# A change to a kernel

A Trainium2 kernel in Tile. Each change is traced through the code before it is run; then its result is given, and at the end why.

## The inputs

From the reference program:

~~~python
D_MODEL = 2048
BATCH = 1
SEQ = 512
DEPTH = 1
HEAD_DIM = 64
A_Q_HEADS = 12
A_KV_HEADS = 4
A_GROUP = A_Q_HEADS // A_KV_HEADS
WINDOW = 128
BLOCK = 128
B_HEADS = 12
C_HEADS = 4
C_HEAD_DIM = 128
MEM_TOKENS = 256
N_BRANCHES = 3
A_WIDTH = A_Q_HEADS * HEAD_DIM
A_KV_WIDTH = A_KV_HEADS * HEAD_DIM
B_WIDTH = B_HEADS * HEAD_DIM
C_WIDTH = C_HEADS * C_HEAD_DIM
EPS = 1e-6
NEG = -1e30
IN_SIZES = (A_WIDTH, A_KV_WIDTH, A_KV_WIDTH, A_WIDTH,
            B_WIDTH, B_WIDTH, B_WIDTH, B_WIDTH, B_HEADS,
            C_WIDTH, C_WIDTH,
            N_BRANCHES * D_MODEL)
IN_WIDTH = sum(IN_SIZES)
IN_OFFSETS = tuple(int(o) for o in np.cumsum(IN_SIZES)[:-1])
kernel_name = "hybrid_swa_fox_memory_gated_block"
_drawn_inputs = setup_inputs
def setup_inputs(seed: int = 0) -> dict:
    key = jax.random.key(seed)
    ks = jax.random.split(key, 20)
    f32 = jnp.float32
    nrm = lambda k, shape: jax.random.normal(k, shape, f32)
    return {
        "x": nrm(ks[0], (BATCH, SEQ, D_MODEL)),
        "mem": nrm(ks[1], (BATCH, MEM_TOKENS, D_MODEL)),
        "norm_gain": 1.0 + 0.02 * nrm(ks[2], (DEPTH, D_MODEL)),
        "mem_norm_gain": 1.0 + 0.02 * nrm(ks[3], (DEPTH, D_MODEL)),
        "w_in": nrm(ks[4], (DEPTH, D_MODEL, IN_WIDTH)) * D_MODEL ** -0.5,
        "b_forget": 3.0 + 0.5 * nrm(ks[5], (DEPTH, B_HEADS)),
        "q_gain_a": 1.0 + 0.02 * nrm(ks[6], (DEPTH, HEAD_DIM)),
        "k_gain_a": 1.0 + 0.02 * nrm(ks[7], (DEPTH, HEAD_DIM)),
        "sinks_a": 0.5 * nrm(ks[8], (DEPTH, A_Q_HEADS)),
        "q_gain_b": 1.0 + 0.02 * nrm(ks[9], (DEPTH, HEAD_DIM)),
        "k_gain_b": 1.0 + 0.02 * nrm(ks[10], (DEPTH, HEAD_DIM)),
        "q_gain_c": 1.0 + 0.02 * nrm(ks[11], (DEPTH, C_HEAD_DIM)),
        "k_gain_c": 1.0 + 0.02 * nrm(ks[12], (DEPTH, C_HEAD_DIM)),
        "w_mem_kv": nrm(ks[13], (DEPTH, D_MODEL, 2 * C_WIDTH)) * D_MODEL ** -0.5,
        "w_branch_a": nrm(ks[14], (DEPTH, A_WIDTH, D_MODEL)) * A_WIDTH ** -0.5,
        "w_branch_b": nrm(ks[15], (DEPTH, B_WIDTH, D_MODEL)) * B_WIDTH ** -0.5,
        "w_branch_c": nrm(ks[16], (DEPTH, C_WIDTH, D_MODEL)) * C_WIDTH ** -0.5,
        "w_out": nrm(ks[17], (DEPTH, D_MODEL, D_MODEL)) * D_MODEL ** -0.5,
    }
def setup_inputs(seed=0):
    import zlib
    import numpy as np
    out = dict(_drawn_inputs(seed))
    spreads = {}
    factors = {'norm_gain': 8.0,
     'mem_norm_gain': 8.0,
     'b_forget': 2.972,
     'q_gain_a': 8.0,
     'k_gain_a': 8.0,
     'sinks_a': 200.0,
     'q_gain_b': 8.0,
     'k_gain_b': 8.0,
     'q_gain_c': 8.0,
     'k_gain_c': 8.0}
    for name, (base, spread) in spreads.items():
        noise = np.random.default_rng([zlib.crc32(name.encode()), seed]).standard_normal(out[name].shape)
        drawn = base * np.exp(spread * noise) if base else spread * noise
        out[name] = __import__('jax').numpy.asarray(drawn.astype(out[name].dtype))
    for name, factor in factors.items():
        out[name] = (out[name] * factor).astype(out[name].dtype)
    return out
~~~

## The kernel

This version passes the check below. Parts that the changes do not touch are left out, as marked.

~~~python
import heapq
import itertools
from contextlib import ExitStack
import numpy as np
import concourse.bass as bass
import concourse.tile as tile
from concourse import mybir
from concourse._compat import with_exitstack
from concourse.masks import make_identity
F32 = mybir.dt.float32
F32R = mybir.dt.float32r
AF = mybir.ActivationFunctionType
# ... lines 13 to 15 left out
P = 128
D = 2048
S = 512
M = 256
KT = D // P
NT = S // P
EPS = 1e-6
# ... lines 23 to 26 left out
UK = 2
# ... lines 28 to 35 left out
def tile_hybrid_block(ctx, tc, xT, x, memT, mem, ng, mng, w_in, b_forget, gqa, gka, sinks, gqb, gkb, gqc, gkc,
                      w_mem, w_a, w_b, w_c, w_out, relm, out):
    nc = tc.nc
    ve, ac, po, pe, sy = nc.vector, nc.scalar, nc.gpsimd, nc.tensor, nc.sync
    cp = ctx.enter_context(tc.tile_pool(name="cp", bufs=1))
    yp = ctx.enter_context(tc.tile_pool(name="yp", bufs=1))
    wp = ctx.enter_context(tc.tile_pool(name="wp", bufs=2))
# ... lines 43 to 49 left out
    ah = [cp.tile([P, UK, S], F32R, name=f"ah{i}", tag=f"ah{i}") for i in range(KT // UK)]
    al = [cp.tile([P, UK, S], F32R, name=f"al{i}", tag=f"al{i}") for i in range(KT // UK)]
    def place(n, name, dtype=F32):
        return yp.tile([P, 2, S], dtype, tag=f"ys{n}", name=name)
    ys = {}
    def ysv(br, i):
        if (br, i // 2) not in ys:
            ys[br, i // 2] = place({"B": 0, "A": 3, "C": 6}[br] + i // 2, f"ys{br}{i // 2}")
        return ys[br, i // 2][:, i % 2, :]
    rstdb = cp.tile([P, S], F32, name="rstdb")
    relt = cp.tile([P, 256], F32, name="relt")
    ngt = cp.tile([P, KT], F32, name="ngt")
    mngt = cp.tile([P, KT], F32, name="mngt")
    ac.dma_start(out=ngt, in_=ng)
    gains = {}
    mhalf = cp.tile([P, 8], F32, name="mhalf")
# ... lines 66 to 86 stand in the diff
    rstd, rstd2, mrstd = rstds[:, 0:NT], rstds[:, NT:2 * NT], rstds[:, 2 * NT:2 * NT + 2]
    cq = cp.tile([P, NT, 12], F32, name="cq")
    cdram = nc.dram_tensor("c_rows", (12, S), F32, kind="Internal").ap()
    ysd = {n: nc.dram_tensor(f"ys_{n}", (k * P, S), F32, kind="Internal").ap() for n, k in (("A", 6), ("B", 6), ("C", 4))}
    gdr = [nc.dram_tensor(f"gates_{i}", (S, D), F32, kind="Internal").ap() for i in range(3)]
    yad = nc.dram_tensor("y_alpha", (D // 2, 1024), F32, kind="Internal").ap()
    xad = nc.dram_tensor("x_alpha", (D // 2, 1024), F32, kind="Internal").ap()
    xbd = nc.dram_tensor("x_beta", (D // 2, 768), F32, kind="Internal").ap()
    cnt = [0]
    agenda, seq = [], itertools.count()
    clock = [0.0]
    def at_slot(t, f):
        heapq.heappush(agenda, (t, next(seq), f))
    def later(dt, f):
        at_slot(clock[0] + dt, f)
    def tick():
        clock[0] += 0.5
        while agenda and agenda[0][0] <= clock[0]:
# ... lines 105 to 116 left out
    class Chain:
        def __init__(self, base, steps):
            self.base = base
            self.steps = list(steps)
            chains.append(self)
        def advance(self):
            while self.steps and self.base + self.steps[0][0] <= clock[0]:
                o, takes, f = self.steps[0]
                if any(free[n] < takes.count(n) for n in takes):
                    self.base = clock[0] + 0.5 - o
# ... lines 127 to 129 left out
                self.steps.pop(0)
                f()
            if not self.steps:
                chains.remove(self)
                chain_end[0] = clock[0]
    def w_tile(which, dtype=F32R):
        return wp.tile([P, 2, 512], dtype, tag=f"w{which}", name=f"w{which}{cnt[0]}")
    def weights(r0, segs, rows):
# ... lines 138 to 140 left out
        for w, c0, cn in segs:
            if rows:
                src = w[r0:r0 + 2 * P, c0:c0 + cn].rearrange("(k p) n -> p k n", p=P)
            else:
                src = w[r0:r0 + P, c0:c0 + 2 * cn].rearrange("p (k n) -> p k n", n=cn)
            sy.dma_start(out=raw[:, :, n:n + cn], in_=src)
            n += cn
        return raw, n
    def w_split(raw, n):
        h, l = w_tile("b"), w_tile("c")
        res = []
        for i in range(2):
            hi, lo = h[:, i, :], l[:, i, :]
            ac.copy(hi[:, :n], raw[:, i, :n])
# ... lines 155 to 164 left out
    class Stream:
# ... lines 166 to 170 left out
        def add(self, name, segs, kind, act, nkt, evac, pre=None):
            banks = {}
            nu = nkt if kind == "mem" else nkt // UK
            for u in range(nu):
                self.units.append((name, segs, kind, act, evac, pre, u, nu, banks))
        def fetch(self, i):
            while self.fetched <= min(i, len(self.units) - 1):
                name, segs, kind, act, evac, pre, u, nu, banks = self.units[self.fetched]
                self.raw[self.fetched] = weights(u * P if kind == "mem" else u * UK * P, segs, kind != "mem")
                self.fetched += 1
        def load(self, i):
            while self.next_load <= min(i, len(self.units) - 1):
                j = self.next_load
                name, segs, kind, act, evac, pre, u, nu, banks = self.units[j]
                if pre is not None and kind != "mem":
                    pre(u)
                if j == 0:
                    self.loaded[j] = first_unit(segs)
                    self.fetched = 1
                else:
                    self.fetch(j)
                    self.loaded[j] = w_split(*self.raw.pop(j))
                    if kind == "mem":
                        pre(u)
                self.next_load += 1
        def run(self, i):
            self.load(i + 1)
            if i >= 8:
                self.fetch(i + 2)
            name, segs, kind, act, evac, pre, u, nu, banks = self.units[i]
            ws = self.loaded.pop(i)
            xh, xl = act(u)
            last = u == nu - 1
            if kind == "mem":
                work = [(2 * c + t, c, 0, t) for c in range(2) for t in range(2)]
            elif last:
                work = [(b, k, k, b) for b in range(4) for k in range(UK)]
            else:
                work = [(b, k, k, b) for k in range(UK) for b in range(4)]
            todo = {}
            for b, w, k, t in work:
                todo[b] = todo.get(b, 0) + 3
                if u == 0 and b not in banks:
                    banks[b] = bank(2 + b // 2, f"{name}_{b}")
            fresh = set(banks) if u == 0 else set()
            seqs = []
            for b, w, k, t in work:
                hi, lo, n = ws[w]
                c = slice(t * P, (t + 1) * P)
                if kind == "chan":
                    pb = banks[b]
                    ops = [(hi[:, c], xh[:, k, :]), (hi[:, c], xl[:, k, :]), (lo[:, c], xh[:, k, :])]
                else:
                    pb = banks[b][:, :n]
                    ops = [(xh[:, k, c], hi[:, :n]), (xh[:, k, c], lo[:, :n]), (xl[:, k, c], hi[:, :n])]
                seqs.append([(b, pb, a, m) for a, m in ops])
            if i == 0:
                seqs = [[q[o] for q in seqs[4 * k:4 * k + 4]] for k in range(UK) for o in range(3)]
            done = 0
            for ops in seqs:
                for b, pb, a, m in ops:
                    todo[b] -= 1
                    pe.matmul(pb, a, m, start=b in fresh, stop=last and not todo[b])
                    fresh.discard(b)
                    done += 1
                    if last and not todo[b]:
                        evac(b, banks[b])
                    if done % 3 == 0:
                        tick()
    st = Stream()
    def act_x(u):
        return ah[u], al[u]
    tok = tc.tile_pool(name="tok", bufs=1)
# ... lines 244 to 250 stand in the diff
        return lambda: ve.scalar_tensor_tensor(out=al[u][:, k, :], in0=t[:, k, :], scalar=g, in1=f32(ah[u][:, k, :]),
                                               op0=ALU.mult, op1=ALU.subtract)
    def first_unit(segs):
        (w, c0, n), = segs
        raw, h, l = w_tile("a", F32), w_tile("b"), w_tile("c")
        t = earlyp.tile([P, UK, S], F32, tag="xraw", bufs=3, name="xraw0")
        res = []
        for k in range(UK):
            sy.dma_start(out=t[:, k, :], in_=xT[k * P:(k + 1) * P, :])
            sy.dma_start(out=raw[:, k, :n], in_=w[k * P:(k + 1) * P, c0:c0 + n])
        for k in range(UK):
            hi, lo = h[:, k, :], l[:, k, :]
            low = x_part(0, t, k)
            ve.tensor_copy(hi[:, :n], raw[:, k, :n])
# ... lines 265 to 271 stand in the diff
            return
        t = earlyp.tile([P, UK, S], F32, tag="xraw", bufs=3, name=f"xraw{u}")
# ... lines 274 to 295 stand in the diff
        rb = sbank("rstd_rows")
        for t in range(NT):
            pe.matmul(rb[:, t * P:(t + 1) * P], bb[:, t, :], ident, start=(t == 0), stop=(t == NT - 1))
        ve.tensor_copy(rstdb, rb)
    def power(out_ap, v, n):
# ... lines 301 to 318 stand in the diff
        n = nh * hd
        r = cp.tile([P, 3, 8], F32, tag="nr", bufs=4, name=f"nr_{name}")
        ss, v, rs = (r[:, i, :nh] for i in range(3))
        tv = t.rearrange("p (h d) -> p h d", d=hd)
        def square():
            j = tokp.tile([P, 512], F32, tag="sc", bufs=2, name=f"sq_{name}")
            ac.activation(j[:, :n], t, AF.Square)
            later(1, lambda: mean(j))
        def mean(j):
            ve.tensor_reduce(ss, j[:, :n].rearrange("p (h d) -> p h d", d=hd), axis=AX.X, op=ALU.add)
            ve.tensor_scalar(v, ss, 1.0 / hd if bare is None else rstd2[:, bare:bare + 1], EPS, op0=ALU.mult, op1=ALU.add)
            power(rs, v, nh)
        def scale():
            if bare is not None:
                ve.tensor_scalar(rs, rs, rstd[:, bare:bare + 1], None, op0=ALU.mult)
            ve.tensor_tensor(tv, tv, rs.unsqueeze(2).to_broadcast([P, nh, hd]), op=ALU.mult)
        later(wait, square)
        later(wait + 3, scale)
    toks = {}
    klt, kcnt = [], [0]
    def evac_qk(key, tag, n, hd, bufs, scale=rstd, nt=NT, after=None, wait=0.5):
        nh = n // hd
        state = {}
        def f(b, pb, c0=0):
            if after is not None:
                after(b, pb)
            if b == 0:
                state["t"] = tokp.tile([P, nt, n], F32, tag=tag, bufs=bufs, name=f"t_{key}")
            t = state["t"]
            if scale is None:
                ac.copy(t[:, b, :], pb[:, c0:c0 + n])
            else:
                ac.activation(t[:, b, :], pb[:, c0:c0 + n], AF.Copy, scale=scale[:, b:b + 1])
            normalise(t[:, b, :], nh, hd, f"{key}{b}", wait, b if scale is None else None)
            if b == nt - 1:
                toks[key] = t
        return f
    def evac_v(key, nh):
        state = {}
        def f(b, pb, c0=0):
            if b == 0:
                state["v"] = tokp.tile([P, NT, nh, P], F32R, tag="V", bufs=1, name=f"V_{key}")
            v = state["v"]
            n = nh * 64
            src = pb[:, c0:c0 + n].rearrange("p (h d) -> p h d", d=64)
            ac.activation(v[:, b, :, 0:64], src, AF.Copy, scale=rstd[:, b:b + 1])
            ve.scalar_tensor_tensor(out=v[:, b, :, 64:128], in0=src, scalar=rstd[:, b:b + 1],
                                    in1=f32(v[:, b, :, 0:64]), op0=ALU.mult, op1=ALU.subtract)
            if b == NT - 1:
                toks[key] = v
        return f
    fl = cp.tile([P, NT, 12], F32, name="fl")
    def evac_f(b, pb):
        ve.scalar_tensor_tensor(out=fl[:, b, :], in0=pb[:, 384:396], scalar=rstd[:, b:b + 1], in1=bfor,
                                op0=ALU.mult, op1=ALU.add)
        if b == NT - 1:
            later(5, forget)
    def forget():
        def T(n):
            return earlyp.tile([P, NT * 12], F32, name=f"f_{n}")
        xv = fl.rearrange("p t h -> p (t h)")
        a, e, d, r, s, z, q, lf = (T(n) for n in "aedrszql")
        ops = [lambda: ve.scalar_tensor_tensor(out=a, in0=xv, scalar=-1.0, in1=xv, op0=ALU.mult, op1=ALU.max),
               lambda: ac.activation(e, a, AF.Exp, scale=-1.0),
# ... lines 383 to 387 left out
               lambda: ve.tensor_scalar(q, z, 1.0 / 15, None, op0=ALU.mult)]
        for c in (13, 11, 9, 7, 5, 3):
            ops.append(lambda c=c: ve.scalar_tensor_tensor(out=q, in0=q, scalar=1.0 / c, in1=z, op0=ALU.add, op1=ALU.mult))
        ops += [lambda: ve.scalar_tensor_tensor(out=q, in0=q, scalar=1.0, in1=s, op0=ALU.add, op1=ALU.mult),
                lambda: ve.tensor_scalar(d, xv, 0.0, None, op0=ALU.min),
                lambda: ve.scalar_tensor_tensor(out=lf, in0=q, scalar=-2.0, in1=d, op0=ALU.mult, op1=ALU.add)]
        for n, f in enumerate(ops):
# ... lines 395 to 397 left out
    def forget_rows(lfv):
# ... lines 399 to 401 left out
        for t in range(NT):
            pe.transpose(tp[:12, t * P:(t + 1) * P], lfv[:, t, :], ident)
        rows = earlyp.tile([12, S], F32, name="f_rows")
        ve.tensor_copy(rows, tp[:12, :])
        zero = earlyp.tile([12, S], F32, name="f_zero")
        po.memset(zero, 0.0)
        cr = earlyp.tile([12, S], F32, name="f_cum")
        ve.tensor_tensor_scan(cr, rows, zero, 0.0, op0=ALU.add, op1=ALU.add)
        sy.dma_start(out=cdram, in_=cr)
        later(5, lambda: forget_cols(cr))
    def forget_cols(cr):
        free["T"] -= 1
        later(1, lambda: release("T"))
        tq = tbank("f_tq")
        for t in range(NT):
            pe.transpose(tq[:, t * 12:(t + 1) * 12], cr[:, t * P:(t + 1) * P], ident[:12, :12])
        ve.tensor_copy(cq.rearrange("p t h -> p (t h)"), tq[:, :48])
    class Attn:
        pass
    at = Attn()
    def tbank(name):
        return bank(0, name)
    def sbank(name):
        return bank(1, name)
# ... lines 426 to 432 left out
    def q_stack(tb, half, g, name, n=S):
        q = at.p.tile([P, S], F32R, tag="Q", bufs=3, name=name)
        r = slice(half * 64, half * 64 + 64)
        ac.activation(q[0:64, :], tb[r, :], AF.Copy, scale=g[r, :])
        later(1, lambda: ve.scalar_tensor_tensor(out=q[64:128, :], in0=tb[r, :], scalar=g[r, :], in1=f32(q[0:64, :]),
                                                 op0=ALU.mult, op1=ALU.subtract))
        return q
    def k_stack(tb, half, g, name):
        kh = at.p.tile([P, S], F32R, tag="KH", bufs=3, name=name)
# ... lines 442 to 444 left out
        ac.activation(kh[0:64, :], tb[r, :], AF.Copy, scale=g[r, :])
        later(1, lambda: ve.scalar_tensor_tensor(out=kl[0:64, :], in0=tb[r, :], scalar=g[r, :], in1=f32(kh[0:64, :]),
                                                 op0=ALU.mult, op1=ALU.subtract))
        ac.activation(kh[64:128, :], tb[r, :], AF.Copy, scale=g[r, :])
        return kh, kl
    def split(dst_hi, dst_lo, src):
        ac.copy(dst_hi, src)
        def low():
            ve.tensor_tensor(dst_lo, src, f32(dst_hi), op=ALU.subtract)
            release("T")
        later(0.5, low)
    def pv_out(av, dst, half, name):
        def copy():
            tmp = tokp.tile([P, 512], F32, tag="sc", bufs=2, name=name)
            ac.copy(tmp[0:64, :], av[64:128, :])
# ... lines 460 to 468 left out
    def scaled(p, den, i):
        ve.reciprocal(den[:, 4 + i:5 + i], den[:, i:i + 1])
        po.tensor_scalar(p, p, den[:, 4 + i:5 + i], None, op0=ALU.mult)
    def head_B(h, kv):
        s = {}
        def s1(i):
# ... lines 475 to 482 left out
            sb = sbank(f"sB{h}_{i}")
# ... lines 484 to 486 left out
            ve.tensor_tensor_reduce(out=pi, in0=sb[:, :n], in1=bi[:, :n], scale=-1.0, scalar=3.0e38,
                                    op0=ALU.add, op1=ALU.min, accum_out=nm)
            release("bias")
            later(0.5, lambda: ac.activation(pi, pi, AF.Exp, bias=nm, scale=-1.0, accum_out=den[:, i:i + 1]))
# ... lines 491 to 493 left out
            bi = at.p.tile([P, S], F32, tag="bias", bufs=2, name=f"biB{h}_{i}")
# ... lines 495 to 524 left out
        steps = [(o[2], ["bias"], lambda: sb(0)), (o[3], ["bias"], lambda: sb(1)), (o[4], ["P"], lambda: s1(0)),
                 (o[5], [], lambda: s1(1)), (o[6], ["bias"], lambda: sb(2)), (o[7], ["bias"], lambda: sb(3)),
# ... lines 527 to 531 left out
    def head_A(h, kv):
        s = {}
        def s1(pr):
            q, kh, kl, v, hv = kv()
            if pr == 0:
                bi = s["bi"] = at.p.tile([P, S], F32, tag="bias", bufs=2, name=f"biA{h}")
                po.tensor_scalar(bi[:, :256], relt, -float(slopes[h]), None, op0=ALU.mult)
                p = at.p.tile([P, 1280], F32, tag="P", bufs=2, name=f"pA{h}")
                s["den"] = cp.tile([P, 16], F32, tag="den", bufs=2, name=f"denA{h}")
                s["p"] = p[:, :1028].rearrange("p (i k) -> p i k", k=257)
                ve.tensor_copy(s["p"][:, :, 256:257], nsink[:, h:h + 1].unsqueeze(1).to_broadcast([P, NT, 1]))
            bi, den, pv = s["bi"], s["den"], s["p"]
            sb = sbank(f"sA{h}_{pr}").rearrange("p (i k) -> p i k", k=256)
# ... lines 545 to 547 left out
            for i in (2 * pr, 2 * pr + 1):
                c = P if i == 0 else 0
                nm = den[:, 8 + i:9 + i]
                ve.tensor_tensor_reduce(out=pv[:, i, c:256], in0=sb[:, i % 2, c:], in1=bi[:, c:256], scale=-1.0,
                                        scalar=nsink[:, h:h + 1], op0=ALU.add, op1=ALU.min, accum_out=nm)
                later(0.5, lambda i=i, c=c, nm=nm: ac.activation(
                    pv[:, i, c:257], pv[:, i, c:257], AF.Exp, bias=nm, scale=-1.0, accum_out=den[:, i:i + 1]))
                later(2, lambda i=i, c=c: scaled(pv[:, i, c:256], den, i))
        def s2(g):
# ... lines 557 to 562 left out
            for j in (2 * g, 2 * g + 1):
                pe.transpose(tb[:, c:c + P], pv[:, j, 128:256], ident)
                c += P
                if j < NT - 1:
# ... lines 567 to 570 left out
        def s3():
            q, kh, kl, v, hv = kv()
            av = avbank(f"avA{h}")
            for j in (0, 2, 1, 3):
                n = 256 if j < 3 else 128
                for w, t in enumerate((s["hi"], s["lo"])):
# ... lines 577 to 584 left out
    def head_C(h, kv):
        s = {}
        def s1(pr):
            qh, ql, kh, kl, vh, vl = kv()
            if pr == 0:
                p = at.p.tile([P, 1280], F32, tag="P", bufs=2, name=f"pC{h}")
# ... lines 591 to 593 left out
            sb = sbank(f"sC{h}_{pr}").rearrange("p (i k) -> p i k", k=M)
# ... lines 595 to 602 left out
            for i in (2 * pr, 2 * pr + 1):
                later(0.5, lambda i=i: ac.activation(pv[:, i, :], sb[:, i % 2, :], AF.Exp, bias=nm[:, i % 2:i % 2 + 1],
                                                     scale=1.0, accum_out=den[:, i:i + 1]))
                later(2, lambda i=i: scaled(pv[:, i, :], den, i))
        def s2(j):
# ... lines 608 to 612 left out
            for i in range(NT):
                pe.transpose(tb[:, i * P:(i + 1) * P], pv[:, i, j * P:(j + 1) * P], ident)
            split(s["hi"][:, j * S:(j + 1) * S], s["lo"][:, j * S:(j + 1) * S], tb)
        def s3():
# ... lines 617 to 620 left out
            for j in range(2):
                ph, pl = s["hi"][:, j * S:(j + 1) * S], s["lo"][:, j * S:(j + 1) * S]
# ... lines 623 to 626 left out
            later(1, lambda: ac.copy(y, av))
# ... lines 628 to 633 left out
    def plan(bases, heads):
        t0 = clock[0]
        for base, steps in zip(bases, heads, strict=True):
            Chain(t0 + base, steps)
    def heads_B(part):
        cache = {}
        def prep(pr, which):
            if which == "q":
                cb = at.p.tile([P, 2, S], F32, tag="cb", bufs=2, name=f"cb{part}{pr}")
                for e in range(2):
                    h = part * 6 + 2 * pr + e
                    sy.dma_start(out=cb[:, e, :], in_=cdram[h:h + 1, :].partition_broadcast(P))
                cache[pr, "c"] = cb
            src = toks[f"{which}B{part}"]
            tb = heads_T(src, pr * P, NT, f"t{which}B{part}{pr}")
            f, g = (q_stack, "qb") if which == "q" else (k_stack, "kb")
            cache[pr, which] = [f(tb, e, gains[g], f"{which}B{part}{pr}{e}") for e in range(2)]
            later(1, lambda: release("T"))
        def mk(hl):
            def kv():
                q, k = cache[hl // 2, "q"][hl % 2], cache[hl // 2, "k"][hl % 2]
                return q, k[0], k[1], toks[f"vB{part}"], hl, cache[hl // 2, "c"][:, hl % 2, :]
            pre = [(STEPS_B[0], ["T", "Q", "Q", "cb"], lambda: prep(hl // 2, "q")),
                   (STEPS_B[1], ["T", "KH", "KH", "KL", "KL"], lambda: prep(hl // 2, "k"))] if hl % 2 == 0 else []
            return pre + head_B(part * 6 + hl, kv)
        return [mk(hl) for hl in range(6)]
    def heads_A():
        qc_, kc_ = {}, {}
        def prep_q(h):
            part, pr = h // 6, (h % 6) // 2
            tq = heads_T(toks[f"qA{part}"], pr * P, NT, f"tqA{h}")
            qc_[h // 2] = [q_stack(tq, e, gains["qa"], f"qA{h}{e}") for e in range(2)]
            later(1, lambda: release("T"))
        def prep_k(g):
            tk = heads_T(toks["kA"], (g // 2) * P, NT, f"tkA{g}")
            kc_[g] = k_stack(tk, g % 2, gains["ka"], f"kA{g}")
# ... lines 670 to 678 left out
    def heads_C():
        cache = {}
        def prep_q(h):
            tq = heads_T(toks[f"qC{h // 2}"], (h % 2) * P, NT, f"tqC{h}")
            qh = at.p.tile([P, S], F32R, tag="Q", bufs=3, name=f"qhC{h}")
            ql = at.p.tile([P, S], F32R, tag="Q", bufs=3, name=f"qlC{h}")
            ac.activation(qh, tq, AF.Copy, scale=gains["qc"])
            later(1, lambda: ve.scalar_tensor_tensor(out=ql, in0=tq, scalar=gains["qc"], in1=f32(qh),
                                                     op0=ALU.mult, op1=ALU.subtract))
            cache["q", h] = (qh, ql)
            later(1, lambda: release("T"))
        def prep_k(h):
            tk = heads_T(toks["mk"], h * P, 2, f"tkC{h}")
            kh = at.p.tile([P, S], F32R, tag="KH", bufs=3, name=f"khC{h}")
            kl = at.p.tile([P, S], F32R, tag="KH", bufs=3, name=f"klC{h}")
            ac.activation(kh[:, :M], tk[:, :M], AF.Copy, scale=gains["kc"])
            later(1, lambda: ve.scalar_tensor_tensor(out=kl[:, :M], in0=tk[:, :M], scalar=gains["kc"],
                                                     in1=f32(kh[:, :M]), op0=ALU.mult, op1=ALU.subtract))
            cache["k", h] = (kh[:, :M], kl[:, :M])
            later(1, lambda: release("T"))
        def mk(h):
            def kv():
                return cache["q", h] + cache["k", h] + toks["mv"]
            return [(STEPS_C[0], ["T", "Q", "Q"], lambda: prep_q(h)), (STEPS_C[1], ["T", "KH", "KH"], lambda: prep_k(h))] + head_C(h, kv)
        return [mk(h) for h in range(4)]
    def two(f, g, split_at):
        def e(b, pb):
            f(b, pb, 0)
            g(b, pb, split_at)
        return e
# ... lines 709 to 715 stand in the diff
        st.add(f"vB{part}", [(w_in, VB + c, 384)], "tok", act_x, KT, evac_v(f"vB{part}", 6))
    b_chunks(0)
    n_p1 = len(st.units)
    b_chunks(1)
    n_p2 = len(st.units)
    for part in range(2):
        st.add(f"qA{part}", [(w_in, QA + part * 384, 384)], "tok", act_x, KT, evac_qk(f"qA{part}", "tq", 384, 64, 2))
    st.add("kvA", [(w_in, KA, 512)], "tok", act_x, KT, two(evac_qk("kA", "tk", 256, 64, 1), evac_v("vA", 4), 256))
    n_p3 = len(st.units)
    mact = {}
    def load_m(k0):
        if k0 == 0:
            mem_acts(0)
        if k0 % 2 == 1 and k0 + 1 < KT:
            mem_acts((k0 + 1) // 2)
    def mem_acts(u):
        t = tokp.tile([P, 512], F32, tag="sc", bufs=2, name=f"mraw{u}")
        tv = t.rearrange("p (k n) -> p k n", k=UK)
        sy.dma_start(out=tv, in_=memT[u * UK * P:(u + 1) * UK * P, :].rearrange("(k p) n -> p k n", p=P))
        hl = place(6 + u % 2, f"mhl{u}", F32R)
        h, l = (hl[:, i, :].rearrange("p (k n) -> p k n", k=UK) for i in range(2))
        mact[u] = (h, l)
        def part(k):
            g = mngt[:, u * UK + k:u * UK + k + 1]
            ac.activation(h[:, k, :], tv[:, k, :], AF.Copy, scale=g)
            later(0.5, lambda: ve.scalar_tensor_tensor(out=l[:, k, :], in0=tv[:, k, :], scalar=g, in1=f32(h[:, k, :]),
                                                       op0=ALU.mult, op1=ALU.subtract))
        for k in range(UK):
            if u == 0:
                part(k)
            else:
                later(1 + 0.5 * k, lambda k=k: part(k))
    ev_mk = evac_qk("mk", "tkC", 512, 128, 1, scale=mrstd, nt=2, wait=3)
    mvs = {}
    def evac_m(b, pb):
# ... lines 751 to 757 left out
        ac.activation(v[:, 0, t, :], pb, AF.Copy, scale=mrstd[:, t:t + 1])
        ve.scalar_tensor_tensor(out=v[:, 1, t, :], in0=pb, scalar=mrstd[:, t:t + 1], in1=f32(v[:, 0, t, :]),
                                op0=ALU.mult, op1=ALU.subtract)
        if t == 1:
            toks["mv"] = (v[:, 0], v[:, 1])
    ev_c = [evac_qk(f"qC{i}", "tq", 256, 128, 2) for i in range(2)]
    zorder = (("B", 0), ("B", 2), ("B", 4), ("A", 0), ("A", 2), ("A", 4), ("C", 0), ("C", 2))
    zcol = {"A": ZA, "B": ZB, "C": ZC}
    def evac_z(c):
        state, mul = {}, []
        def f(b, pb):
# ... lines 769 to 772 left out
            if e == 0:
                state[b] = (at.p.tile([P, 2, S], F32, tag="cb", bufs=2, name=f"z{br}{i}") if c < 2
                            else place(b // 2, f"z{br}{i}"))
            z = state[b - e]
            ve.tensor_tensor(z[:, e, :], pb, rstdb, op=ALU.mult)
            if e == 0:
                return
            later(1.5 + 1.5 * b if c == 3 else 0.5, lambda: ve.tensor_tensor(y, y, z, op=ALU.mult))
            def last():
                ve.tensor_tensor(y, y, z, op=ALU.mult)
                sy.dma_start(out=ysd[br][i * P:(i + 2) * P, :].rearrange("(k p) n -> p k n", p=P), in_=y)
            mul.append((z, last))
            if b == 3:
                tail = c == 3
                later(8 if tail else 1, lambda: [ac.activation(z, z, AF.Sigmoid) for z, _ in mul])
# ... lines 788 to 794 left out
    st.add("mem", [(w_mem, 0, 512)], "mem", lambda u: tuple(a[:, u % UK:u % UK + 1, :] for a in mact[u // UK]), KT,
# ... lines 796 to 812 left out
    def fetch_x(xs, u, dram):
        sy.dma_start(out=xs, in_=dram[u * 2 * P:(u + 1) * 2 * P, :].rearrange("(k p) n -> p k n", p=P))
    def blocks(xs):
        return xs.rearrange("p k (t n) -> p (k t) n", t=2)
    def parts(hi, lo, src, dt=0.5):
        ac.copy(hi, src)
        later(dt, lambda: ve.tensor_tensor(lo, src, f32(hi), op=ALU.subtract))
# ... lines 820 to 826 left out
        ve.tensor_tensor(out, a, b, op=ALU.add)
    def sub(out, a, b):
        ve.tensor_tensor(out, a, b, op=ALU.subtract)
    def plan_sums(t0):
        def one(u, n):
            xa, xb = (place(i, f"x{i}s{u}").rearrange("p k (t n) -> p (k t) n", t=2) for i in (n, n + 1))
            a, s1, s2, d = (xa[:, i, :] for i in range(4))
            s3, c, s4, b = (xb[:, i, :] for i in range(4))
            rows = [slice((2 * u + k) * P, (2 * u + k + 1) * P) for k in range(2)]
            halves = [slice(0, 256), slice(256, 512)]
            for dst, k, h in ((a, 0, 0), (b, 0, 1), (c, 1, 0), (d, 1, 1)):
                sy.dma_start(out=dst, in_=xT[rows[k], halves[h]])
            def norm(dst, k, h):
                ve.scalar_tensor_tensor(out=dst, in0=dst, scalar=ngt[:, 2 * u + k:2 * u + k + 1],
                                        in1=rstdb[:, halves[h]], op0=ALU.mult, op1=ALU.mult)
            def store():
                r = slice(u * P, (u + 1) * P)
                sy.dma_start(out=xad[r, :].rearrange("p (k n) -> p k n", n=256), in_=xa)
                sy.dma_start(out=xbd[r, :].rearrange("p (k n) -> p k n", n=256), in_=xb[:, 0:3, :])
            steps = [lambda: (norm(a, 0, 0), norm(b, 0, 1)), lambda: (norm(c, 1, 0), norm(d, 1, 1)),
                     lambda: (add(s1, b, d), sub(s2, s1, a)), lambda: (sub(s3, a, b), sub(s4, c, s2)), store]
            for i, f in enumerate(steps):
                later(5.5 + 1.5 * i, f)
        for u in range(NP):
            at_slot(t0 + (0, 9, 18, 27, 44, 72, 100, 128)[u], lambda u=u: one(u, 3 + 2 * (u % 2)))
    class Late:
        def __init__(self):
            self.units = []
            self.done = {"load": 0, "sums": 0, "early": 0, "split": 0}
# ... lines 856 to 859 left out
        def run(self, lo, hi):
            for i in range(lo, hi):
                self.step("load", i + 3)
                self.step("split", i + 1)
                later(0.5, lambda: self.step("sums", i + 2))
                later(2, lambda: self.step("early", i + 2))
                self.units[i].run()
# ... lines 867 to 879 left out
    class Product:
# ... lines 881 to 883 left out
        def load(self):
            w, c, k = self.dram, self.c, 2 * self.u * P
            if self.pre is not None:
                self.pre(self.u)
            self.raw = raw = raw_tile()
            if self.second:
                sy.dma_start(out=raw[:, 0:2, :], in_=w[k + P:k + 2 * P, c:c + 1024].rearrange("p (a n) -> p a n", a=2))
                sy.dma_start(out=raw[:, 2, :], in_=w[k:k + P, c + 512:c + 1024])
            else:
                sy.dma_start(out=raw[:, 0:2, :], in_=w[k:k + P, c:c + 1024].rearrange("p (a n) -> p a n", a=2))
                sy.dma_start(out=raw[:, 2:4, :], in_=w[k + P:k + 2 * P, c:c + 1024].rearrange("p (a n) -> p a n", a=2))
# ... lines 895 to 903 left out
        def half(self, n):
# ... lines 905 to 907 left out
            src = self.raw[:, some[0]:some[-1] + 1:max(some[-1] - some[0], 1), :]
# ... lines 909 to 917 left out
        def run(self):
            u = self.u
            xh, xl = ay[u] if self.second else ax[u]
            count = [0]
            for n, (m, xa, wa) in enumerate(SECOND if self.second else FIRST):
                hi, lo = self.w[wa]
                for t in range(2):
                    if u == 0:
                        self.banks[m, t] = bank(self.tags[n], f"{m}_{wcnt[0]}_{t}")
                    o = self.banks[m, t]
                    c = slice(t * P, (t + 1) * P)
                    for i, (x, w) in enumerate(((xh, hi), (xl, hi), (xh, lo))):
                        mm(count, o, x[:, xa, c], w, start=(u == 0 and i == 0), stop=(u == NP - 1 and i == 2))
                    if u == NP - 1:
                        self.done(m, t, o)
    class Blocks:
        def __init__(self, w, c, tags, finish, resid=None):
# ... lines 935 to 1002 left out
    def plan_x(left):
# ... lines 1004 to 1007 left out
        def beta(u):
# ... lines 1009 to 1011 left out
            sy.dma_start(out=xs, in_=xbd[u * P:(u + 1) * P, :].rearrange("p (k n) -> p k n", n=256))
            later(5, lambda: parts(*y_tiles(u, "x"), xs, 1))
        t0 = left - 32
        for u in range(NP):
            later(max(0, t0 - 16 + 2.5 * u), lambda u=u: beta(u))
            later(t0 - 0.5 + 4 * u, lambda u=u: alpha(u))
        for dt, what, i in ((11, "load", 0), (15, "load", 1), (19, "load", 2), (21, "sums", 0), (23, "sums", 1), (25, "sums", 2),
                            (28, "early", 0)):
            later(t0 + dt, lambda what=what, i=i: late.step(what, i))
        later(left - 2.5, lambda: late.step("split", 0))
        later(left - 0.5, lambda: late.step("early", 1))
    def gates(gi, cpair):
        c = cpair * 1024
        def finish(h, t, r):
            def fin():
                ac.activation(r, r, AF.Sigmoid)
                ac.dma_start(out=gdr[gi][tiles_of(t)[h], c:c + 1024].rearrange("p (a n) -> p a n", a=2), in_=r)
            later(4, fin)
        turn = 3 * (len(late.units) // (2 * NP))
        tags = [(turn + n) % 4 for n in range(4)]
        b = Blocks(w_in, GATE + gi * D + c, (tags, tags), finish)
# ... lines 1033 to 1041 left out
    def plan_ys():
        def one(br, p, q):
            xs = place(3 + q % 2, f"y{br}{p}")
            fetch_x(xs, p, ysd[br])
            def two():
                h = cp.tile([P, UK, S], F32R, tag=f"ah{q}", name=f"ysh{q}")
                l = cp.tile([P, UK, S], F32R, tag=f"al{q}", name=f"ysl{q}")
# ... lines 1049 to 1055 left out
    class Branch:
        def __init__(self, cg, bi, p, banks, g):
            self.cg, self.bi, self.p, self.banks, self.g = cg, bi, p, banks, g
        def load(self):
            br, w, npair, gi, base = BR[self.bi]
            self.raw = raw_tile()
            sy.dma_start(out=self.raw[:, 0:2, :],
                         in_=w[self.p * 2 * P:(self.p + 1) * 2 * P, self.cg * 512:(self.cg + 1) * 512]
                         .rearrange("(k p) n -> p k n", p=P))
# ... lines 1065 to 1068 left out
        def split(self):
# ... lines 1070 to 1072 left out
            if self.p == 0:
                for i in range(2):
                    t = r_tile(f"g{br}")
                    sy.dma_start(out=t, in_=gdr[gi][i * 2 * P:(i + 1) * 2 * P, self.cg * 512:(self.cg + 1) * 512]
                                 .rearrange("(b p) n -> p b n", p=P))
                    self.g[2 * i], self.g[2 * i + 1] = t[:, 0, :], t[:, 1, :]
        def run(self):
            br, w, npair, gi, base = BR[self.bi]
            xh, xl = y_split[base + self.p]
            first, last = self.p == 0, self.p == npair - 1
            if first:
                self.banks["tags"] = tags = ((2, 3), (0, 1))[ucnt[0] % 2]
                for b in range(4):
                    self.banks[b] = bank(tags[b // 2], f"u{br}{self.cg}_{b}")
                ucnt[0] += 1
            count = [0]
            for b in range(4):
                c = slice(b * P, (b + 1) * P)
                for k in range(2):
                    for i, (x, wt) in enumerate(((xh, self.hi), (xl, self.hi), (xh, self.lo))):
                        mm(count, self.banks[b], x[:, k, c], wt[:, k, :], start=(first and k == 0 and i == 0),
                           stop=(last and k == 1 and i == 2))
                if last:
                    self.evac(b)
            if self.cg == 3 and last and self.bi == 0:
                plan_y()
        def evac(self, b):
            o, g = self.banks[b], self.g[b]
            if self.bi == 0:
# ... lines 1102 to 1104 left out
                ve.tensor_tensor(y_acc[b], o, g, op=ALU.mult)
                return
            y = y_acc[b]
            ve.tensor_tensor(g, o, g, op=ALU.mult)
            if self.bi == 1:
                po.tensor_tensor(y, y, g, op=ALU.add)
# ... lines 1111 to 1114 left out
    def plan_y():
        def one(u):
            xs = blocks(place(3 + u % 2, f"ya{u}"))
            sy.dma_start(out=xs, in_=yad[u * P:(u + 1) * P, :].rearrange("p (k n) -> p k n", n=256))
# ... lines 1119 to 1121 left out
    def flip(cg, y, tags):
# ... lines 1123 to 1131 left out
        def out(u, banks):
# ... lines 1133 to 1135 left out
            for dst, j, h in ((b, 0, 1), (d, 1, 1), (a, 0, 0), (c, 1, 0)):
                ac.copy(dst, banks[j][:, h * 256:(h + 1) * 256])
            def sums():
# ... lines 1139 to 1142 left out
                if cg < 3:
                    sy.dma_start(out=yad[u * P:(u + 1) * P, :].rearrange("p (k n) -> p k n", n=256), in_=xa)
# ... lines 1145 to 1150 left out
    for cg in range(4):
        for bi, (br, w, npair, gi, base) in enumerate(BR):
# ... lines 1153 to 1156 left out
    def outputs(cpair, tags):
        c = cpair * 1024
        cols = slice(c, c + 1024)
        def finish(h, t, r):
            (ac if h else sy).dma_start(out=out[tiles_of(t)[h], cols].rearrange("p (a n) -> p a n", a=2), in_=r)
        return Blocks(w_out, c, tags, finish, resid=x)
# ... lines 1163 to 1167 left out
            for t in range(2):
                later(7 + 2 * t, lambda t=t: left.add_resid(0, t))
    left.plan(1, left.second_1)
    left.plan(0, left.first_2, left_resid)
    right.plan(0, right.first_1)
    right.plan(1, right.second_2, lambda u: right.load_resid() if u == 0 else None)
    def run(lo, hi):
        for k in range(lo, hi):
            st.run(k)
    manual = tc.manual_schedule(engines={mybir.EngineType.PE, mybir.EngineType.DVE, mybir.EngineType.Activation, mybir.EngineType.Pool})
    manual.__enter__()
    wz = earlyp.tile([P, S], F32R, name="wz")
    ve.memset(rstdb, 0.0)
    ve.tensor_copy(wz, rstdb)
    wb = tbank("warm_up")
# ... lines 1183 to 1195 stand in the diff
    for e in range(2):
        kt = at.p.tile([P, S], F32R, name=f"kl{e}", tag=f"kl{e}")
        po.memset(f32(kt[64:128, :]), 0.0)
        klt.append(kt)
    plan(BASES_B[0], heads_B(0))
    run(n_p1, n_p2)
    plan(BASES_B[1], heads_B(1))
    run(n_p2, n_p3)
    plan(BASES_A, heads_A())
    run(n_p3, n_p4)
    plan(BASES_C, heads_C())
    k = n_p4
    while k < n_p5 - 8 and (chains or k < n_p4 + 10 or clock[0] < chain_end[0] + 1.5):
        run(k, k + 1)
        k += 1
# ... lines 1211 to 1213 left out
    with tc.tile_pool(name="gp", bufs=1) as pool:
        gp.append(pool)
        plan_x(4 * (n_p5 - k))
        run(k, n_p5)
        late.run(0, n_gates - 8)
        plan_ys()
        late.run(n_gates - 8, len(late.units))
        flush()
        manual.__exit__(None, None, None)
_NAMES = ["xT", "x", "memT", "mem", "ng", "mng", "w_in", "b_forget", "gqa", "gka", "sinks", "gqb", "gkb", "gqc", "gkc",
          "w_mem", "w_a", "w_b", "w_c", "w_out", "relm"]
def kernel(**inputs):
    import concourse.bacc as bacc
    from concourse.bass_utils import run_bass_kernel_spmd
    def layer(n):
        return np.asarray(inputs[n])[0]
    xi, mi = layer("x"), layer("mem")
    rel = np.arange(P)[:, None] + P - np.arange(2 * P)[None, :]
    relm = np.where((rel >= 0) & (rel < P), rel, 1e33).astype(np.float32)
    vals = {
        "xT": xi.T, "x": xi, "memT": mi.T, "mem": mi,
        "ng": layer("norm_gain").reshape(KT, P).T, "mng": layer("mem_norm_gain").reshape(KT, P).T,
        "w_in": layer("w_in"), "b_forget": layer("b_forget").reshape(1, 12), "sinks": layer("sinks_a").reshape(1, 12),
        "gqa": layer("q_gain_a").reshape(64, 1), "gka": layer("k_gain_a").reshape(64, 1),
        "gqb": layer("q_gain_b").reshape(64, 1), "gkb": layer("k_gain_b").reshape(64, 1),
        "gqc": layer("q_gain_c").reshape(128, 1), "gkc": layer("k_gain_c").reshape(128, 1),
        "w_mem": layer("w_mem_kv"), "w_a": layer("w_branch_a"), "w_b": layer("w_branch_b"), "w_c": layer("w_branch_c"),
        "w_out": layer("w_out"), "relm": relm,
# ... lines 1242 to 1244 left out
    for n in _NAMES:
        a = np.ascontiguousarray(vals[n])
        arrays[f"in_{n}_dram"] = a
        args[n] = nc.dram_tensor(f"in_{n}_dram", a.shape, mybir.dt.from_np(a.dtype), kind="ExternalInput").ap()
    out = nc.dram_tensor("out_0_dram", (S, D), F32, kind="ExternalOutput").ap()
# ... lines 1250 to 1252 left out
    return r.results[0]["out_0_dram"].reshape(1, S, D)
~~~

## The check

Each version is built for the chip and then run in the instruction-level simulator with its race detector on. The run must end, and the outputs must be finite and agree with the reference within bounds. A version can fail by a data race, a semaphore race, a deadlock, NaN or inf, wrong values, a read of memory that it has not written, or a refusal by the build. The simulator fills memory that was never written with NaN and refuses most reads of bytes that still belong to an earlier tile. Tile gives a tile its slot at its first write; tiles of one tag take their slots in the order in which the code first writes them, while other ready work may be reordered; a deadlock over slots is found when the kernel is built.

## Change 1, to the kernel above

~~~diff
--- before.py
+++ after.py
@@ -66,21 +66,23 @@
     po.memset(mhalf, -0.5)
     ac.activation(relt[:, :8], mhalf, AF.Exp)
     def late_constants():
-        sy.dma_start(out=mngt, in_=mng)
-        sy.dma_start(out=bfor, in_=b_forget.partition_broadcast(P))
-        sy.dma_start(out=nsink, in_=sinks.partition_broadcast(P))
-        later(20, lambda: po.tensor_scalar(nsink, nsink, -1.0, None, op0=ALU.mult))
-        sy.dma_start(out=relt, in_=relm)
-        for name, g, d in (("qa", gqa, 64), ("ka", gka, 64), ("qb", gqb, 64), ("kb", gkb, 64), ("qc", gqc, 128), ("kc", gkc, 128)):
+        def gain(name, g, d):
             t = cp.tile([P, 1], F32, name=f"g_{name}")
             for o in range(0, P, d):
                 sy.dma_start(out=t[o:o + d, :], in_=g)
             if name[0] == "q":
                 t2 = cp.tile([P, 1], F32, name=f"gs_{name}")
-                later(20, lambda t=t, t2=t2, d=d: ve.tensor_scalar(t2, t, float(np.float32(d) ** np.float32(-0.5)), None,
-                                                                   op0=ALU.mult))
+                later(8, lambda t=t, t2=t2: ve.tensor_scalar(t2, t, float(np.float32(d) ** np.float32(-0.5)), None, op0=ALU.mult))
                 t = t2
             gains[name] = t
+        steps = [lambda: sy.dma_start(out=bfor, in_=b_forget.partition_broadcast(P))]
+        steps += [lambda a=a: gain(*a) for a in (("qb", gqb, 64), ("kb", gkb, 64))]
+        steps += [lambda: sy.dma_start(out=nsink, in_=sinks.partition_broadcast(P)),
+                  lambda: sy.dma_start(out=relt, in_=relm), lambda: sy.dma_start(out=mngt, in_=mng),
+                  lambda: po.tensor_scalar(nsink, nsink, -1.0, None, op0=ALU.mult)]
+        steps += [lambda a=a: gain(*a) for a in (("qa", gqa, 64), ("ka", gka, 64), ("qc", gqc, 128), ("kc", gkc, 128))]
+        for i, f in enumerate(steps):
+            later(3 * i, f)
     nsink = cp.tile([P, 12], F32, name="nsink")
     bfor = cp.tile([P, 12], F32, name="bfor")
     rstds = cp.tile([P, 16], F32, name="rstds")
@@ -244,7 +246,6 @@
     tokp = tok.__enter__()
     early = tc.tile_pool(name="early", bufs=1)
     earlyp = early.__enter__()
-    acc = earlyp.tile([P, UK, S], F32, name="acc")
     def x_part(u, t, k):
         g = ngt[:, u * UK + k:u * UK + k + 1]
         ac.activation(ah[u][:, k, :], t[:, k, :], AF.Copy, scale=g)
@@ -265,7 +266,6 @@
             ve.tensor_sub(lo[:, :n], raw[:, k, :n], f32(hi[:, :n]))
             low()
             res.append((hi, lo, n))
-        later(1, lambda: ac.activation(acc, t, AF.Square))
         return res
     def load_x(u):
         if u == 0:
@@ -274,22 +274,22 @@
         sy.dma_start(out=t, in_=xT[u * UK * P:(u + 1) * UK * P, :].rearrange("(k p) n -> p k n", p=P))
         for k in range(UK):
             x_part(u, t, k)()
-        sq = earlyp.tile([P, UK, S], F32, tag="xsq", bufs=2, name=f"xsq{u}")
-        def square():
-            ac.activation(sq, t, AF.Square)
-            po.tensor_tensor(acc, acc, sq, op=ALU.add)
-        later(1.5, square)
-    def x_norm():
-        ones = earlyp.tile([P, 2], F32, name="ones")
-        po.memset(ones, 1.0)
-        b = sbank("x_ss")
-        ve.tensor_tensor(acc[:, 0, :], acc[:, 0, :], acc[:, 1, :], op=ALU.add)
-        for t in range(NT):
-            pe.matmul(b[:, 2 * t:2 * t + 2], acc[:, 0, t * P:(t + 1) * P], ones, start=(t == 0), stop=(t == NT - 1))
-        v = earlyp.tile([P, NT], F32, name="v_x")
-        ve.tensor_scalar(v, b[:, :2 * NT].rearrange("p (t c) -> p t c", c=2)[:, :, 0], 1.0 / D, EPS, op0=ALU.mult, op1=ALU.add)
-        power(rstd, v, NT)
-        later(2, lambda: ve.scalar_tensor_tensor(out=rstd2, in0=rstd, scalar=1.0 / 64, in1=rstd, op0=ALU.mult, op1=ALU.mult))
+    def square_sums(src, t, c, ss):
+        r = earlyp.tile([P, 1024], F32, tag="xtok", bufs=4, name=f"xt{t}{c}")
+        sy.dma_start(out=r, in_=src[t * P:(t + 1) * P, c * 1024:(c + 1) * 1024])
+        later(6, lambda: ac.activation(r, r, AF.Square, accum_out=ss[:, t, c:c + 1]))
+    def root(ss, out_ap, n):
+        v = earlyp.tile([P, n], F32, name=f"v_{n}")
+        ve.tensor_tensor(v, ss[:, :, 0], ss[:, :, 1], op=ALU.add)
+        ve.tensor_scalar(v, v, 1.0 / D, EPS, op0=ALU.mult, op1=ALU.add)
+        power(out_ap, v, n)
+    def x_norm(t0):
+        ss = earlyp.tile([P, NT, 2], F32, name="ss_x")
+        for n in range(2 * NT):
+            at_slot(t0 + 3 * n, lambda n=n: square_sums(x, n // 2, n % 2, ss))
+        at_slot(t0 + 6 * NT + 5, lambda: root(ss, rstd, NT))
+        at_slot(t0 + 6 * NT + 7, lambda: ve.scalar_tensor_tensor(out=rstd2, in0=rstd, scalar=1.0 / 64, in1=rstd, op0=ALU.mult,
+                                                                 op1=ALU.mult))
     def x_rows():
         bb = earlyp.tile([P, NT, P], F32, name="rstd_cols")
         ve.tensor_copy(bb, rstd.unsqueeze(2).to_broadcast([P, NT, P]))
@@ -301,18 +301,9 @@
         po.tensor_tensor(out_ap, v, mhalf[:, :n], op=ALU.pow)
     def mem_norm(t0):
         ss = earlyp.tile([P, 2, 2], F32, name="ss_m")
-        def load(t, c):
-            r = earlyp.tile([P, 1024], F32, tag="xtok", bufs=2, name=f"xt{t}{c}")
-            sy.dma_start(out=r, in_=mem[t * P:(t + 1) * P, c * 1024:(c + 1) * 1024])
-            later(10, lambda: ac.activation(r, r, AF.Square, accum_out=ss[:, t, c:c + 1]))
-        def finish():
-            v = earlyp.tile([P, 2], F32, name="v_m")
-            ve.tensor_tensor(v, ss[:, :, 0], ss[:, :, 1], op=ALU.add)
-            ve.tensor_scalar(v, v, 1.0 / D, EPS, op0=ALU.mult, op1=ALU.add)
-            power(mrstd, v, 2)
         for k in range(4):
-            at_slot(t0 + 6 * k, lambda k=k: load(k // 2, k % 2))
-        at_slot(t0 + 32, finish)
+            at_slot(t0 + 4 * k, lambda k=k: square_sums(mem, k // 2, k % 2, ss))
+        at_slot(t0 + 24, lambda: root(ss, mrstd, 2))
     def qk_tile(name, tag, n, bufs):
         return tokp.tile([P, NT, n], F32, tag=tag, bufs=bufs, name=name)
     def normalise(t, nh, hd, name, wait, bare=None):
@@ -709,7 +700,7 @@
     def b_chunks(part):
         c = part * 384
         st.add(f"qB{part}", [(w_in, QB + c, 384)], "tok", act_x, KT,
-               evac_qk(f"qB{part}", "tq", 384, 64, 2, **({} if part else {"scale": None, "wait": 12})),
+               evac_qk(f"qB{part}", "tq", 384, 64, 2, **({} if part else {"scale": None, "wait": 25})),
                None if part else load_x)
         segs = [(w_in, KB + c, 384)] + ([] if part else [(w_in, FB, 12)])
         st.add(f"kB{part}", segs, "tok", act_x, KT, evac_qk(f"kB{part}", "tk", 384, 64, 1, after=None if part else evac_f))
@@ -1183,13 +1174,12 @@
     for _ in range(5):
         pe.matmul(wb, wz[:, :P], wz, start=True, stop=True)
     st.load(1)
-    at_slot(20, late_constants)
-    at_slot(36.5, x_norm)
-    run(0, 8)
-    mem_norm(clock[0] + 4)
-    later(20, x_rows)
-    plan_sums(clock[0] + 26)
-    run(8, n_p1)
+    at_slot(40, late_constants)
+    x_norm(20)
+    at_slot(56, x_rows)
+    mem_norm(60)
+    plan_sums(60)
+    run(0, n_p1)
     early.__exit__(None, None, None)
     atp = tc.tile_pool(name="at", bufs=1)
     at.p = atp.__enter__()
~~~

### Trace

**Step 1. Hunks in order.**
- `late_constants`: gain loads become `gain(name, g, d)`; ten or so steps run at 3-slot spacing. Touches `bfor`, `nsink`, `relt`, `mngt`, `g_*`, `gs_*` in `cp`.
- `acc` removed from `earlyp`; `first_unit` and `load_x` lose their squares, so tag `xsq` goes.
- `x_norm(t0)` rebuilt: `square_sums` loads rows of `x` into tag `xtok` (bufs 2 becomes 4), squares with `accum_out`, and `root` replaces the matmul by `ones`. PSUM use `x_ss` and tile `ones` go.
- `mem_norm` shares `square_sums` and `root`.
- qB0 wait goes from 12 to 25.
- Driver: absolute slots 20, 40, 56, 60, 60, and one `run(0, n_p1)`.

**Step 2. The clock.** Everything now rests on slot numbers. A token unit has `for k in range(UK) for b in range(4)`, 8 entries of 3 matmuls, 24 in all. `if done % 3 == 0: tick()` gives 8 ticks of 0.5, so 4 slots a unit. An entry has `nkt // UK` = 8 units, 32 slots. Thus qB0 spans 0 to 32, kB0 32 to 64, vB0 64 to 96, and `n_p1` = 24 units ends at 96. Every event planned at 96 or below is emitted while `earlyp` is open.

**Step 3. Constants.** Does any step run after its reader? `late_constants` fires at 40. `later(3 * i, f)` gives: `bfor` 40, qb 43, kb 46, `nsink` 49, `relt` 52, `mngt` 55, negation of `nsink` 58, qa 61, ka 64, qc 67, kc 70. Scaled copies come 8 later: qb 51, qa 69, qc 75. The first reader of `bfor` is `evac_f` in kB0's last unit, about 60.5. `gains["qb"]` and `gains["kb"]` are read by `heads_B(0)`, planned at 96. `nsink` and `relt` are read in `head_A`, planned after `n_p3`; `mngt` in `mem_acts`, loaded after `n_p3`. The negation stands behind its DMA in emission order and Tile tracks the dependency. All writers precede their readers.

**Step 4. Closures in `gain`.** Could the multiplication read `t2` as its own input, since `t = t2` follows? `lambda t=t, t2=t2:` binds before the reassignment, and `d` belongs to one call of `gain`. `gain(*a)` uses `a=a`. The k gains skip the branch. For d = 64 the loop `range(0, P, d)` writes rows 0-63 and 64-127; for 128 it writes once. Every byte of `t` is filled.

**Step 5. The new sums of squares.** `square_sums(x, n // 2, n % 2, ss)` for n = 0: rows 0-127, columns 0-1023; n = 3: t=1, c=1, rows 128-255, columns 1024-2047; n = 7: rows 384-511, columns 1024-2047. `x` is (512, 2048), so the bounds hold. The tile is (128, 1024) fp32, 4 KiB a partition. `ac.activation(r, r, AF.Square, accum_out=ss[:, t, c:c + 1])` covers all eight `ss` elements. The accumulator output sums along the free dim, as the ScalarE tables page of the Trainium skill states, giving half a token's sum of squares. The former code squared ungained `xT`; the new one squares ungained `x`. The quantity is the same.

**Step 6. Is `root` before the last square?** Loads occur at 20, 23, ..., 41; squares at 26, ..., 47. `root` is at 20 + 24 + 5 = 49, and `rstd2` at 51. `root` adds `ss[:, :, 0]` and `ss[:, :, 1]` (P×4), scales by 1/D, adds EPS, then `power(rstd, v, 4)` on Pool reads `mhalf[:, :4]` of an 8-wide tile. All operands are SBUF, which Pool may use. `rstd` holds mean square to the power -0.5.

**Step 7. Readers of `rstd` and `rstd2`.** qB0 is raw (`scale` None). Its evacuations come after matmuls 6, 12, 18, 24 of the last unit, at clocks 28.5, 29.5, 30.5, 31.5. With wait 25 the squares run at 53.5 to 56.5, `mean` at 54.5 to 57.5 reading `rstd2` (written at 51), and `scale` at 56.5 to 59.5 reading `rstd` (49). With the old wait, `mean` would have fallen at 41.5; the new constant covers it. kB0 scales at 60.5 and later; vB0 later still.

**Step 8. Slots of `nr` and `sc`.** Does the longer wait cross kB0's tiles? qB0's four `nr` tiles are first written at 54.5 to 57.5 and last read by 59.5. kB0's first `nr` write is at 60.5 + 0.5 + 1 = 62. With bufs=4 the order is old before new. `sc` holds one tile from square to mean, 1 slot, with bufs=2, so no cycle arises.

**Step 9. `xtok` with 4 slots.** Tile n is written at 20 + 3n and reused by n + 4 at 32 + 3n, after the square of n at 26 + 3n has been emitted. Twelve tiles: eight of x, then mem at 60, 64, 68, 72, with squares at 66 to 78. Each release precedes the next claim in emission order, so the ACT order under `manual_schedule` has no cycle with the loads. Names `xt00` to `xt11` occur for both x and mem, but the tag is explicit and governs the slots; no printed line looks tiles up by name.

**Step 10. Space and removed buffers.** Removed: `acc` 4 KiB and two `xsq` 8 KiB. Added: two more `xtok`, 8 KiB, plus small tiles. `earlyp` shrinks by almost 4 KiB. `xraw` now ends its life after `x_part`, earlier than before. The printed readers of `acc` are all removed. `v_4` and `v_2` have different names.

**Step 11. `x_rows` at 56 and `plan_sums(60)`.** `x_rows` reads `rstd`, written at 49, and fills `rstdb`. The first `norm` is at 60 + 5.5 = 65.5, so it sees real values rather than the initial zeros. Before, these fell at 52 and 63.5. The last `one` is at 60 + 128 = 188, its store at 199.5. Tags `ys3` to `ys6` are needed next by heads A and mem after `n_p3` (72 units, 288). The two-slot shift meets nothing. Bank tag 1 has lost `x_ss`, so `rstd_rows` has one neighbour fewer.

**Step 12. Closing of `early`.** `mem_norm(60)` ends with `root(ss, mrstd, 2)` at 84, behind the last square at 78. `forget` still starts from the same kB0 evacuation plus 5; its spacing lines are left out and unchanged. No new event exceeds 96 except the sums, which use `yp`, not `earlyp`.

**Step 13. Weighing.** No fault was found. The riskiest new access is qB0's `mean` reading `rstd2` at 54.5; the writer at `t0 + 6 * NT + 7` = 51 together with `"wait": 25` closes it. Remaining doubt is in unseen lines, such as the tick body, and in the repeated tile names. The forecast is that this version passes.

Verdict before the run: it passes the check (chance of passing: 91 in 100).

### Result

The version passed the check. It also gave the right result on a Trainium2 chip.

## Why change 1 passed

A near version deadlocked:

~~~text
DeadlockException: Deadlock detected!
Tile x3s2_1207 (needed by I-1209, InstDMACopy from kernel.py::829) is waiting for a slot of tag 'ys3' of pool 'yp' (bufs=1); all of that tag's slots are held by x3s0_1195.
Tile x4s2_1208 (needed by I-1210, InstDMACopy from kernel.py::829) is waiting for a slot of tag 'ys4' of pool 'yp' (bufs=1); all of that tag's slots are held by x4s0_1196.
Tile x5s3_1213 (needed by I-1215, InstDMACopy from kernel.py::829) is waiting for a slot of tag 'ys5' of pool 'yp' (bufs=1); all of that tag's slots are held by x5s1_1201.
[cut]
~~~

From that version to this one:

~~~diff
--- before.py
+++ after.py
@@ -1179,6 +1179,6 @@
     at_slot(56, x_rows)
     mem_norm(60)
+    plan_sums(60)
     run(0, n_p1)
-    at_slot(58, lambda: plan_sums(60))
     early.__exit__(None, None, None)
     atp = tc.tile_pool(name="at", bufs=1)
~~~

The easiest break is the emission slot of each `one(u, ...)`. Units 0 and 2 share tags `ys3` and `ys4`, units 1 and 3 share `ys5` and `ys6`, each with one slot in `yp`.

Here `plan_sums(60)` stands before `run(0, n_p1)`, so the absolute slots lie ahead: units 0 to 3 start at 60, 69, 78, 87. Unit 0's store is emitted at 60 + 11.5 = 71.5, before unit 2 at 78; unit 1's at 80.5, before unit 3 at 87.

The near version registered it after `run(0, n_p1)`, at clock 96. Slots 60 to 87 were then past, so the next tick emits all four units at once, as the message's names x3s0, x5s1, x3s2 and x5s3 show. All first `norm` steps fall 5.5 later, all sums later still. DVE is in `manual_schedule`, so unit 2's `norm` precedes unit 0's `add` and `sub`. That `norm` needs unit 2's load, which waits for x3s0's slot; x3s0 is freed only after unit 0's store, which needs those sums. The waits come from the message, the order from the code; the DVE link is likely, since the message is cut.

The rule, from the code: `while agenda and agenda[0][0] <= clock[0]` runs overdue events together.

The trace in hindsight. Right forecast, but step 11 reaches the deciding place only in part. It counts the last unit at 188 with its store at 199.5, and checks the next users of the tags, yet never tests the reuse inside `plan_sums`: unit 2 at 78 against unit 0's store at 71.5. Nor does any step ask whether the absolute slots are still ahead when they are registered, though step 2 rightly says that everything rests on slot numbers.

Steps 12 and 13 lean on left-out lines: the spacing inside `forget` and the tick body. The pass settles the step 9 doubt about repeated `xt` names, and the `rstd2` order of step 7 (51 before 54.5).

To carry over. When a change moves work to absolute agenda slots, check that the call registering them runs before the clock reaches them, and that units sharing a one-slot tag stay far enough apart for the earlier unit's last use to be emitted first.
